# A change to a kernel

A Trainium2 kernel in raw Bass. Each change is traced through the code before it is run; then its result is given, and at the end why.

## The inputs

From the reference program:

~~~python
D_MODEL = 1024
BATCH = 1
SEQ = 256
DEPTH = 2
EPS = 1e-6
ROPE_THETA = 10000.0
D_FF = 2816
GDN_HEADS = 4
GDN_DK = 128
GDN_DV = 128
GDN_CONV = 4
GDN_CHUNK = 64
RET_HEADS = 4
RET_DK = 64
RET_DV = 128
RET_CHUNK = 64
DIL_HEADS = 4
DIL_DH = 128
DIL_PATTERNS = ((128, 1), (512, 4), (2048, 16))
DIFF_HEADS = 4
DIFF_DK = 64
DIFF_DV = 128
Q_BLOCK = 128
GDN_QK_W = GDN_HEADS * GDN_DK
GDN_V_W = GDN_HEADS * GDN_DV
GDN_CONV_W = 2 * GDN_QK_W + GDN_V_W
RET_QK_W = RET_HEADS * RET_DK
RET_V_W = RET_HEADS * RET_DV
IN0_SPLITS = (GDN_CONV_W, GDN_V_W, GDN_HEADS, GDN_HEADS, RET_QK_W, RET_QK_W, RET_V_W, RET_V_W)
IN0_W = sum(IN0_SPLITS)
MIX0_W = GDN_V_W + RET_V_W
DIL_W = DIL_HEADS * DIL_DH
DIFF_QK_W = DIFF_HEADS * 2 * DIFF_DK
DIFF_V_W = DIFF_HEADS * DIFF_DV
IN1_SPLITS = (DIL_W, DIL_W, DIL_W, DIFF_QK_W, DIFF_QK_W, DIFF_V_W)
IN1_W = sum(IN1_SPLITS)
MIX1_W = DIL_W + DIFF_V_W
N_EVEN = (DEPTH + 1) // 2
N_ODD = DEPTH // 2
MIX_WIDTH = 1024
A_GROUPS = 4
CHUNK = 128
def setup_inputs(seed=0):
    out = dict(first_inputs(seed))
    for name, value in second_inputs(seed + 1).items():
        if name != "x":
            out[name + "_2"] = value
    return out
def setup_inputs(seed=0):
    import zlib
    import numpy as np
    out = dict(_drawn_inputs(seed))
    spreads = {}
    factors = {'l1_lambda_k1': 8.271,
     'l1_lambda_k2': 7.46,
     'sgu_ln_b_2': 3.824,
     'rwkv_w2_2': 3.825,
     'nsa_cmp_pos_k_2': 8.0,
     'moe_router_b_2': 4.307,
     'l0_ffn2_norm': 2.779,
     'l1_ffn2_norm': 2.936,
     'rwkv_k_k_2': 2.763,
     'rwkv_gn_b_2': 3.156,
     'nsa_cmp_pos_v_2': 2.91,
     'l1_ffn1_norm': 4.294,
     'l1_mix_norm': 3.362,
     'l1_diff_norm': 3.317}
    for name, (base, spread) in spreads.items():
        noise = np.random.default_rng([zlib.crc32(name.encode()), seed]).standard_normal(out[name].shape)
        drawn = base * np.exp(spread * noise) if base else spread * noise
        out[name] = jnp.asarray(drawn.astype(out[name].dtype))
    for name, factor in factors.items():
        out[name] = (out[name] * factor).astype(out[name].dtype)
    return out
~~~

## The kernel

This version passes the check below. Parts that the changes do not touch are left out, as marked.

~~~python
import math
from contextlib import ExitStack
import numpy as np
import concourse.bass as bass
from concourse import mybir
F32 = mybir.dt.float32
F32R = mybir.dt.float32r
BF16 = mybir.dt.bfloat16
ACT = mybir.ActivationFunctionType
ALU = mybir.AluOpType
AX = mybir.AxisListType
P = 128
SEQ, D_MODEL, D_FF = 256, 1024, 2816
TT = SEQ // P
# ... lines 15 to 19 left out
SLOTS = 3
PART = STEP // 3
TURN = 6
# ... lines 23 to 74 left out
def network_kernel(nc, x_in, stream, columns_in, rows_in, tables_in, gains_in, out, marks):
    ctx = ExitStack()
    with ctx:
# ... lines 78 to 157 left out
        norm, ffn, delta, attn = (stages[n] for n in ("norm", "ffn", "delta", "attention"))
        rwkv, sparse, moe, proj, inverse = (stages[n] for n in ("rwkv", "sparse", "moe", "proj", "inverse"))
        def after(label):
            name, n = marks.get(label, ("norm_tensor", 1))
            return progress[name].sem, n
        bank_of, bank_order = {}, []
        def open_bank(pe, label):
            n = len(bank_order)
            bank_of[label] = n % 8
            bank_order.append(label)
            if n >= 8 and bank_order[n - 8] is not None:
                pe.wait_ge(*after(f"used {bank_order[n - 8]}"))
            return psum[:, n % 8, :]
# ... lines 171 to 176 left out
        def skip_banks(position):
            while len(bank_order) % 8 != position:
                bank_order.append(bank_order[len(bank_order) - 8])
        def bank(label):
            return psum[:, bank_of[label], :]
        def open_pair(pe, label):
            if len(bank_order) % 8 == 7:
                skip_banks(0)
# ... lines 185 to 224 left out
        def wait_split(pe, g):
            pe.wait_ge(lo_ready, 2 * g + 2)
            pe.wait_ge(lo_last_ready, g + 1)
# ... lines 228 to 238 left out
        def three_passes(pe, out_, w, x, first, last):
            pe.matmul(out_, w[0], x[0], start=first, stop=False, skip_group_check=True)
# ... lines 241 to 267 left out
        def norm_vector(dve, n):
# ... lines 269 to 272 left out
            for t, q in places(KT, range(TT)):
                dve.wait_ge(*after(f"norm {n} hi {t} {q}"))
                src = bank(f"norm {n} turn {t} {q}")
                for k in range(4):
                    at = normed(t, q, k)
                    dve.scalar_tensor_tensor(hT_lo[at], src[:, k * P:(k + 1) * P], gain_of(n)[:, q + k:q + k + 1], hT_hi[at].bitcast(F32),
                                             ALU.mult, ALU.subtract).then_inc(*norm.vector(f"norm {n} hT {t} {q}"))
                marks[f"used norm {n} turn {t} {q}"] = marks[f"norm {n} hT {t} {q}"]
# ... lines 281 to 313 left out
        def head_vector(dve, n, pairs=PAIRS):
            hi, lo = operand(n)
            for p in pairs:
                dve.wait_ge(*after(f"norm {n} hi {p}"))
                for i in range(2):
                    k = 2 * p + i
                    dve.scalar_tensor_tensor(lo[:, k, :], head_bank(n, p)[:, i * SEQ:(i + 1) * SEQ], gain_of(n)[:, k:k + 1], hi[:, k, :].bitcast(F32),
                                             ALU.mult, ALU.subtract).then_inc(*norm.vector(f"norm {n} hT {k}"))
                marks[f"used norm {n} turn {p}"] = marks[f"norm {n} hT {2 * p + 1}"]
# ... lines 323 to 363 left out
        def turn_vector(dve, name, stage, tiles, ts=range(TT)):
            for t, q in places(tiles, ts):
                dve.wait_ge(*after(f"{name} hi {t} {q}"))
                at, _ = turned(t, q)
                dve.tensor_tensor(hT_lo[at], four(bank(f"{name} turn {t} {q}")), hT_hi[at].bitcast(F32), ALU.subtract) \
                   .then_inc(*stage.vector(f"{name} hT {t} {q}"))
                marks[f"used {name} turn {t} {q}"] = marks[f"{name} hT {t} {q}"]
# ... lines 371 to 374 left out
        def wait_hT(eng, name, t=TT - 1, k=KT - 1):
            eng.wait_ge(*after(f"{name} hT {t} {k - k % 4}"))
# ... lines 377 to 390 left out
        def proj_tensor(pe, name, g0, kinds, source, tiles=KT, between={}, after_first=None, warm=0, after_tile={}, keep_last=False, begun={}):
            for s, kind, j in proj_tiles(kinds):
# ... lines 393 to 397 left out
                for k in range(KT) if (s, j) not in begun else ():
                    if j == 0 and k in FIRST_OF_PART:
                        wait_hi_part(pe, g, FIRST_OF_PART[k])
                    if isinstance(source, int):
                        if s == 0 and j == 0:
                            pe.wait_ge(*after(f"norm {source} hT {k}"))
# ... lines 404 to 506 left out
        def out_tensor(pe, name, at, tiles=KT, after_first=None, warm=0, turns=2, begun={}):
            g0, into_ffn = first_step[at] + STEPS[NETWORK[at][0]] - OUT_STEPS, NETWORK[at + 1][0] == "ffn"
            if into_ffn:
                skip_banks(2 if begun else 0 if after_first is None else 8 - turns)
# ... lines 511 to 543 left out
        def out_pool(pool, at, first=0):
# ... lines 545 to 548 left out
            for g in range(g0 + first, g0 + OUT_STEPS + 1):
                split_lo_last(pool, g, g)
        def out_vector(dve, name, at, ahead=1):
# ... lines 552 to 555 left out
            for s, kind, j in proj_tiles("k" * OUT_STEPS):
# ... lines 557 to 565 left out
                if into_moe and (s, j) == (2, 0):
                    dve.wait_ge(*after(f"moe square 1 {TT - 1}"))
# ... lines 568 to 594 left out
        def ffn_loop(eng, n, step):
            turns = (n - 2) // TURN
            with eng.Fori(0, turns) as i:
                for u in range(TURN):
                    step(2 + u, TURN * i + 2 + u)
            for s in range(2 + turns * TURN, n):
                step(s, s)
        def ffn_tensor(pe, at):
            n, g0, f0 = STEPS[NETWORK[at][0]], first_step[at], ffn_steps_before[at]
            def up(s, sv, peeled=False):
# ... lines 605 to 612 left out
                def extra(ks):
                    for k in ks:
# ... lines 615 to 619 left out
                for k in range(KT):
# ... lines 621 to 623 left out
                    if peeled and s == 0:
# ... lines 625 to 627 left out
                        pe.wait_ge(*after(f"norm {at} hT {k}"))
# ... lines 629 to 637 left out
            def down(s, sv, first, last):
# ... lines 639 to 642 left out
                if first and after_mixer(at):
# ... lines 644 to 659 left out
                for t, h in [(t, h) for t in range(TT) for h in range(2)]:
                    c = slice(2 * D_MODEL + h * 512, 2 * D_MODEL + (h + 1) * 512)
                    ins = three_passes(pe, psum[:, 2 * t + h, :], [x[:, s % 2, t * P:(t + 1) * P] for x in (act_hi, act_lo)],
                                       [x[:, g % 2, c] for x in (w_hi, w_lo)], first, False)
# ... lines 664 to 751 left out
        class Blocks:
            def __init__(self, A, T, U, Y, AM, low=None):
# ... lines 754 to 762 left out
                self.first, self.T = by_matrix(flat(T)[:, 0:n]), by_place(flat(T)[:, n:2 * n])
# ... lines 764 to 779 left out
        def inverse_vector(dve, name, x, meanwhile=None, begun=False, at_level={}, ahead={}):
# ... lines 781 to 783 left out
            dve.tensor_tensor(x.first[:, :, :], over(table("ident_half"), 8), x.AM[:, :, :], ALU.subtract).then_inc(*inverse.vector(f"{name} T 0"))
# ... lines 785 to 827 left out
        def inverse_scalar(act, name, x, meanwhile=None, at_level={}):
# ... lines 829 to 836 left out
            for l in range(1, LEVELS):
                for h in range(2):
# ... lines 839 to 843 left out
                    act.activation(dst, src, ACT.Copy).then_inc(*inverse.scalar(f"{name} Y {l} {h} kept"))
                    if l < LAST:
                        used_pair(f"{name} Y {l} {h}", f"{name} Y {l} {h} kept")
                    else:
                        marks[f"used {name} Y {l} {h}"] = marks[f"{name} Y {l} {h} kept"]
# ... lines 849 to 861 left out
        def inverse_tensor(pe, name, x, warm=0, meanwhile=None, at_level={}):
# ... lines 863 to 869 left out
            for m, j in blocks(0) + blocks(1):
                ins = block(b[side(j), j, m * HALF:(m + 1) * HALF], x.first[side(j), m, :], ident[side(j), side(j)])
            ins.then_inc(*inverse.tensor(f"{name} turn"))
            b = open_pair(pe, f"{name} moved")
            for m, j in blocks(0) + blocks(1):
                ins = block(b[side(m % 2), j, HALF * (m // 2):HALF * (m // 2 + 1)], ident[side(j), side(j)], x.first[side(j), m, :])
# ... lines 876 to 878 left out
            for l in range(1, LEVELS):
# ... lines 880 to 908 left out
                for h in range(2):
                    b = open_pair(pe, f"{name} dU {l} {h}")
                    pe.wait_ge(*after(f"{name} Y {l} {h} kept"))
# ... lines 912 to 916 left out
        class Stream:
            def __init__(self, name, x, first=0, n=8):
                self.name, self.x, self.n = name, x, n
                self.ms, self.qs = slice(first, first + n), slice(first // 2, (first + n) // 2)
# ... lines 921 to 934 left out
        def turn_products(pe, s):
            x, b = s.x, open_pair(pe, s("turn"))
            pe.wait_ge(*after(s("T 0")))
            for m, j in s.products():
                ins = product(pe, b[side(j), j, s.column(m)], x.first[side(j), m, :], ident[side(j), side(j)])
            ins.then_inc(*inverse.tensor(s("turn")))
            b = open_pair(pe, s("moved"))
            for m, j in s.products():
                ins = product(pe, b[side(m % 2), j, s.place(m)], ident[side(j), side(j)], x.first[side(j), m, :])
# ... lines 944 to 973 left out
        def update_products(pe, s, l):
            x, b = s.x, open_pair(pe, s(f"dU {l}"))
            pe.wait_ge(*after(s(f"Y {l} kept")))
            pe.wait_ge(*after(s(f"T {l - 1}" if l > 1 else "T 0 moved")))
            for m, j in s.products():
                if l < LAST or j == 0:
                    ins = product(pe, b[side(j), m % 2, s.place(m)], x.T[side(m % 2), j, m // 2, :], x.Y[side(m % 2), j, m // 2, :])
            ins.then_inc(*inverse.tensor(s(f"dU {l}")))
# ... lines 982 to 991 left out
        def moved_kept_scalar(act, s):
            act.wait_ge(*after(s("moved")))
            act.activation(s.x.T[:, :, s.qs, :], in_pair(pair(s("moved"))[:, :, s.places()]), ACT.Copy).then_inc(*inverse.scalar(s("T 0 moved")))
            used_pair(s("moved"), s("T 0 moved"))
        def update_vector(dve, s, l):
            x, less = s.x, in_pair(pair(s(f"dU {l}"))[:, :, s.places()])
            dve.wait_ge(*after(s(f"dU {l}")))
            if l == BLOCKS:
                dve.wait_ge(*after(s("clear")))
                for j in (1, 0):
                    dve.tensor_tensor(by_parity(x.full[side(j), s.ms, side(j)]), by_parity(x.U[side(j), s.ms, :]), less[side(j)], ALU.subtract) \
                       .then_inc(*inverse.vector(s(f"U {l} {j}")))
                used_pair(s(f"dU {l}"), s(f"U {l} 0"))
                return
            if l == 1:
                dve.wait_ge(*after(s("used turn 0")))
                dve.wait_ge(*after(s("used turn 1")))
            if l < BLOCKS:
                if l > 1:
                    dve.wait_ge(*after(s(f"U {l - 1}")))
                U = by_parity(x.U[:, s.ms, :])
                dve.tensor_tensor(U, U, less, ALU.subtract).then_inc(*inverse.vector(s(f"U {l}")))
            else:
                dve.tensor_scalar(by_parity(x.full[side(0), s.ms, side(1)]), less[side(0)], -1.0, None, ALU.mult).then_inc(*inverse.vector(s(f"U {l}")))
            used_pair(s(f"dU {l}"), s(f"U {l}"))
        def rows_kept_scalar(act, s, l):
            act.wait_ge(*after(s(f"Y {l}")))
            if l < LAST:
                act.activation(s.x.Y[:, :, s.qs, :], in_pair(pair(s(f"Y {l}"))[:, :, s.places()]), ACT.Copy).then_inc(*inverse.scalar(s(f"Y {l} kept")))
                used_pair(s(f"Y {l}"), s(f"Y {l} kept"))
            else:
                act.activation(s.x.Y[:, 0, s.qs, :], bank(s(f"Y {l}"))[:, s.places()].rearrange("p (q c) -> p q c", c=HALF), ACT.Copy) \
                   .then_inc(*inverse.scalar(s(f"Y {l} kept")))
                marks[f"used {s(f'Y {l}')}"] = marks[s(f"Y {l} kept")]
        def back_kept_scalar(act, s, l):
            act.wait_ge(*after(s(f"back {l}")))
            if l < BLOCKS:
                act.activation(s.x.T[:, :, s.qs, :], in_pair(pair(s(f"back {l}"))[:, :, s.places()]), ACT.Copy).then_inc(*inverse.scalar(s(f"T {l}")))
                used_pair(s(f"back {l}"), s(f"T {l}"))
            else:
                act.activation(s.x.T[:, 0, s.qs, :], bank(s(f"back {l}"))[:, s.places()].rearrange("p (q c) -> p q c", c=HALF), ACT.Copy) \
                   .then_inc(*inverse.scalar(s(f"T {l}")))
                marks[f"used {s(f'back {l}')}"] = marks[s(f"T {l}")]
        def back_kept_vector(dve, s, l):
            dve.wait_ge(*after(s(f"back {l}")))
            if l < BLOCKS:
                dve.tensor_copy(s.x.T[:, :, s.qs, :], in_pair(pair(s(f"back {l}"))[:, :, s.places()])).then_inc(*inverse.vector(s(f"T {l}")))
                used_pair(s(f"back {l}"), s(f"T {l}"))
            else:
                dve.tensor_copy(s.x.T[:, 0, s.qs, :], bank(s(f"back {l}"))[:, s.places()].rearrange("p (q c) -> p q c", c=HALF)) \
# ... lines 1042 to 1050 left out
        def begin_vector(dve, s):
            x = s.x
            dve.wait_ge(*inverse.vector.so_far())
            dve.tensor_tensor(x.first[:, s.ms, :], over(table("ident_half"), s.n), x.AM[:, s.ms, :], ALU.subtract).then_inc(*inverse.vector(s("T 0")))
# ... lines 1055 to 1064 left out
        with Arena() as take:
# ... lines 1066 to 1069 left out
            d_k = take("d_k", [P, 4, P])
# ... lines 1071 to 1074 left out
            d_vn = take("d_vn", [P, 4, P])
            d_s1 = take("d_s1", [P, 4, P])
# ... lines 1077 to 1108 left out
        def delta_tensor(pe, at):
            g0 = first_step[at]
            def squared_norms(which, s):
                pe.wait_ge(*after(f"delta square {s}"))
# ... lines 1113 to 1116 left out
            def turns(ts, q):
                for t in ts:
                    b = open_bank(pe, f"delta turn {t} {q}")
                    pe.wait_ge(*after(f"delta {'kept' if q else 'gated'} {t}"))
                    for k in range(q, q + 4):
                        ins = pe.transpose(b[:, (k - q) * P:(k - q + 1) * P], O[:, t, k * P:(k + 1) * P], ident)
                    ins.then_inc(*delta.tensor(f"delta turn {t} {q}"))
# ... lines 1124 to 1148 left out
            def token_rows(i, name, c):
                b = open_bank(pe, f"delta tok {name} {c}")
                pe.wait_ge(*after(f"delta silu {DELTA_T - 1}"))
                for h in range(4):
                    ins = pe.transpose(b[:, h * P:(h + 1) * P], d_chunk(i + h, c), ident)
                ins.then_inc(*delta.tensor(f"delta tok {name} {c}"))
# ... lines 1155 to 1170 left out
            def retention_outputs(t):
                b = open_bank(pe, f"delta ro {t}")
                pe.wait_ge(*after(f"used delta rs {HEADS - 1}"))
                for h in range(HEADS):
                    for j in range(t + 1):
                        first = t * P if j == 0 else SEQ
                        ins = pe.matmul(b[:, h * P:(h + 1) * P], d_st[:, h, first:first + P],
# ... lines 1178 to 1180 left out
            proj_tensor(pe, "delta", g0, D_KINDS, at, between={DELTA_T + 2: decay_rows},
                        after_tile={(DELTA_T + 1, 0): lambda: squared_norms((2, 3, 0, 1), 2),
                                    (DELTA_T + 4, 0): keys_with_keys,
                                    (DELTA_T + 5, 0): lambda: turn_products(pe, d_both)})
            queries_with_keys(0)
            level_products(pe, x, 1)
            queries_with_keys(1)
            update_products(pe, x, 1)
            level_products(pe, y, 1)
            retention_turns()
            level_products(pe, x, 2)
            update_products(pe, y, 1)
            token_rows(8, "v", 0)
            update_products(pe, x, 2)
            level_products(pe, y, 2)
            retention_scores((0, 1))
            level_products(pe, x, 3)
            update_products(pe, y, 2)
            retention_scores((2, 3))
            update_products(pe, x, 3)
            level_products(pe, y, 3)
            token_rows(4, "k", 0)
            level_products(pe, x, 4)
            update_products(pe, y, 3)
            retention_outputs(0)
            update_products(pe, x, 4)
            level_products(pe, y, 4)
            retention_outputs(1)
            level_products(pe, x, 5)
            update_products(pe, y, 4)
            update_products(pe, x, 5)
            level_products(pe, y, 5)
            level_products(pe, x, 6)
            update_products(pe, y, 5)
            update_products(pe, x, 6)
            level_products(pe, y, 6)
            g = g0 + len(D_KINDS)
            w = [x[:, g % 2, :].rearrange("p (k c) -> p k c", k=KT) for x in (w_hi, w_lo)]
            def out_part(t, ks, first=False, last=False):
                for k in ks:
                    ins = three_passes(pe, bank(f"delta out 0 {t}")[:, 0:COLS], [x[:, k, t * P:(t + 1) * P] for x in (hT_hi, hT_lo)],
                                       [x[:, k, 0:COLS] for x in w], first and k == ks[0], last and k == ks[-1])
                return ins
            def with_state(i, name):
                b = open_bank(pe, f"delta {name}")
# ... lines 1226 to 1265 stand in the diff
            out_part(0, range(6, KT))
            turns((0,), 0)
            pe.wait_ge(*after("delta hT 1 4"))
            out_part(1, range(4, KT), first=True)
            out_tensor(pe, "delta", at, after_first=lambda: turns((1,), 0), begun={(0, t): lambda t=t: rest(t) for t in range(TT)})
        def delta_scalar(act, at):
            def does(label, *args, **kw):
                act.activation(*args, **kw).then_inc(*delta.scalar(label))
            def activate(s):
                mine = slice(3 * s, 3 * s + 3)
                act.wait_ge(*after(f"delta conv {s}"))
                does(f"delta silu {s}", d_qkv[:, mine, :], d_qkv[:, mine, :], ACT.Silu)
                if 3 * s < 8:
                    mine = slice(3 * s, min(3 * s + 3, 8))
                    act.wait_ge(*after(f"delta silu {s}"))
                    does(f"delta square {s}", d_square[:, mine, :], d_qkv[:, mine, :], ACT.Square)
            def inverse_roots():
                for q in (2, 3, 0, 1):
                    act.wait_ge(*after(f"delta ss {q}"))
                    scale, bias = (float(P), two_eps) if q < 2 else (1.0, eps)
                    does(f"used delta ss {q}", d_square[:, 2 * q:2 * q + 2, :], bank(f"delta ss {q}").rearrange("p (c t) -> p c t", c=2),
                         ACT.Ln, bias=bias, scale=scale)
                for q in (2, 3, 0, 1):
                    act.wait_ge(*after(f"used delta ss {q}"))
                    does(f"delta root {q}", d_square[:, 2 * q:2 * q + 2, :], d_square[:, 2 * q:2 * q + 2, :], ACT.Exp, scale=-0.5)
            def decays():
                wait_proj(act, "delta", D_KINDS, [DELTA_T])
                does("delta beta", by_chunk(d_beta), d_tok[:, :, B_:B_ + 4], ACT.Sigmoid)
                does("delta ea", d_ea[:, 0:4], row("a_log"), ACT.Exp)
                act.wait_ge(*after("delta neg"))
                does("delta e", d_e, d_neg, ACT.Exp)
                act.wait_ge(*after("delta e"))
                does("delta ln", d_ln, d_e, ACT.Ln, bias=1.0)
            between = {s + 2: lambda s=s: activate(s) for s in range(DELTA_T)}
            del between[DELTA_T + 1]
            def decay_matrices():
                act.wait_ge(*after("delta diff"))
                does("delta D", d_D[:, :, :], d_D[:, :, :], ACT.Exp, scale=-1.0)
                does("delta DT", d_qk[:, :, :], d_qk[:, :, :], ACT.Exp)
                does("delta egc", d_egc, d_gc, ACT.Exp)
# ... lines 1306 to 1310 left out
            def token_rows(name, c, dst, factor):
                act.wait_ge(*after("delta beta"))
                act.wait_ge(*after("delta kdec"))
                act.wait_ge(*after(f"delta tok {name} {c}"))
                for h in range(4):
                    does(f"used delta tok {name} {c}", dst[:, h, :], bank(f"delta tok {name} {c}")[:, h * P:(h + 1) * P], ACT.Copy,
                         scale=factor[:, h:h + 1])
# ... lines 1318 to 1327 left out
            def retention_square():
                act.wait_ge(*after("used delta ro 1"))
                does("delta ret square", d_ret_square[:, :, :], O[:, :, 512:1024], ACT.Square)
# ... lines 1331 to 1335 left out
                does(f"delta hi {t} {q}", hT_hi[turned(t, q)[0]], four(bank(f"delta turn {t} {q}")), ACT.Copy)
            def kept(label, dst):
                act.wait_ge(*after(label))
                does(f"used {label}", dst[:, :, :], four(bank(label)), ACT.Copy)
            def square(t, label, src):
                act.wait_ge(*after(label))
                does(f"delta o square {t}", d_out_square[:, t, :], src, ACT.Square)
            def root(t):
                act.wait_ge(*after(f"delta o sum {t}"))
                does(f"delta o root {t}", d_rms[:, 4 * t:4 * t + 4], d_sum[:, 4 * t:4 * t + 4], ACT.Sqrt, scale=1.0 / P, bias=eps)
            g = first_step[at] + len(D_KINDS)
            x, y = d_streams
            act.wait_ge(*after(f"delta {DELTA_T + 5} last"))
            turn_kept_scalar(act, d_both)
            alike("T 0 moved", "used turn 0")
            rows_kept_scalar(act, x, 1)
            rows_kept_scalar(act, y, 1)
            retention_turns()
            rows_kept_scalar(act, x, 2)
            back_kept_scalar(act, x, 1)
            token_rows("v", 0, d_rhs, d_beta[:, 0:4])
            rows_kept_scalar(act, y, 2)
            gates("delta z", Z)
            split_hi(act, g, g, (2,))
            rows_kept_scalar(act, x, 3)
            back_kept_scalar(act, x, 2)
            rows_kept_scalar(act, y, 3)
            gates("delta rg", RG)
            token_rows("k", 0, d_k, d_kdec[:, 0:4])
            rows_kept_scalar(act, x, 4)
            back_kept_scalar(act, x, 3)
            retention_output(0)
            rows_kept_scalar(act, y, 4)
            split_hi(act, g, g, (0, 1))
            retention_output(1)
            rows_kept_scalar(act, x, 5)
            back_kept_scalar(act, x, 4)
            retention_square()
            rows_kept_scalar(act, y, 5)
            rows_kept_scalar(act, x, 6)
            back_kept_scalar(act, x, 5)
# ... lines 1377 to 1388 stand in the diff
            root(1)
            split_hi(act, g + 1, g + 1, (0,))
            turned_hi(1, 0)
            split_hi(act, g + 1, g + 1, (1, 2))
            out_scalar(act, at, "delta", "delta o", delta, ahead=2, turned=lambda: None)
        def delta_pool(pool, at):
            proj_pool(pool, first_step[at], len(D_KINDS), lasts=range(DELTA_T + 1))
            x, y = d_streams
            level_pool(pool, x, 1)
            level_pool(pool, y, 1)
            pool.wait_ge(*after(f"delta {DELTA_T + 5} last"))
            clear_pool(pool, d_both)
            alike("clear")
            for l in range(2, LAST):
                level_pool(pool, x, l)
                level_pool(pool, y, l)
            out_pool(pool, at, first=1)
        def delta_vector(dve, at):
            def does(label, op, *args, wait=None):
                op(*args).then_inc(*delta.vector(label))
            def settle():
                dve.wait_ge(*delta.vector.so_far())
            def square_sums(t):
                dve.wait_ge(*after(f"delta o square {t}"))
                does(f"delta o sum {t}", dve.tensor_reduce, d_sum[:, 4 * t:4 * t + 4], d_out_square[:, t, :].rearrange("p (h d) -> p h d", d=P), AX.X, ALU.add)
            def normalise(t, src):
                mine = slice(4 * t, 4 * t + 4)
                dve.wait_ge(*after(f"delta o root {t}"))
                does(None, dve.reciprocal, d_rms[:, mine], d_rms[:, mine])
                settle()
                for h in range(4):
                    c = slice(h * P, (h + 1) * P)
                    does(f"delta gated {t}", dve.scalar_tensor_tensor, O[:, t, c], src[:, c], d_rms[:, 4 * t + h:4 * t + h + 1],
                         d_tok[:, t, Z + h * P:Z + (h + 1) * P], ALU.mult, ALU.mult)
            def weighted_gate():
                dve.wait_ge(*after("delta z"))
                for t in range(TT):
                    z = four(d_tok[:, t, Z:Z + 512])
                    does(None, dve.tensor_tensor, z, z, over(row("gdn_norm"), 4), ALU.mult)
            def retention_sums():
                dve.wait_ge(*after("delta ret square"))
                does("delta ret sum", dve.tensor_reduce, d_ret_sum, d_ret_square.rearrange("p t (h d) -> p (t h) d", d=P), AX.X, ALU.add)
            def retention_gated():
                dve.wait_ge(*after("delta ret root"))
                does(None, dve.reciprocal, d_ret_rms, d_ret_rms)
                dve.wait_ge(*after("delta rg"))
                settle()
                for t in range(TT):
                    for h in range(4):
                        y = O[:, t, 512 + h * P:512 + (h + 1) * P]
                        does(f"delta kept {t}", dve.scalar_tensor_tensor, y, y, d_ret_rms[:, 4 * t + h:4 * t + h + 1],
                             d_tok[:, t, RG + h * P:RG + (h + 1) * P], ALU.mult, ALU.mult)
            def turned_lo(t, q):
                dve.wait_ge(*after(f"delta hi {t} {q}"))
                at_ = turned(t, q)[0]
                does(f"delta hT {t} {q}", dve.tensor_tensor, hT_lo[at_], four(bank(f"delta turn {t} {q}")), hT_hi[at_].bitcast(F32), ALU.subtract)
                marks[f"used delta turn {t} {q}"] = marks[f"delta hT {t} {q}"]
# ... lines 1446 to 1518 left out
                rope(0)
                does(None, dve.tensor_tensor, d_qk[:, :, :], d_qk[:, :, :], over(table("incl_t"), 8), ALU.mult)
                does("delta fade", dve.scalar_tensor_tensor, d_fade, d_beta, -1.0, d_egc, ALU.mult, ALU.mult)
            def queries_with_keys(c):
                settle()
                dve.wait_ge(*after(f"delta kq {c}"))
                m = d_qk[:, 4 * c:4 * c + 4, :]
                does(f"used delta kq {c}", dve.tensor_tensor, m, m, four(bank(f"delta kq {c}")), ALU.mult)
            def retention_scores(hs):
                for h in hs:
                    dve.wait_ge(*after(f"delta rs {h}"))
                    does(f"used delta rs {h}", dve.tensor_tensor, d_st[:, h, :], bank(f"delta rs {h}")[:, 0:3 * P],
                         table("ret")[:, 3 * P * h:3 * P * (h + 1)], ALU.mult)
            g = first_step[at] + len(D_KINDS)
            between = {s + 1: lambda s=s: convolve(s) for s in range(DELTA_T - 1)}
            between[DELTA_T], between[DELTA_T + 2] = biased, differences
            later = {DELTA_T + 1: lambda: convolve(DELTA_T - 1), DELTA_T + 2: wide_decays, DELTA_T + 3: beside, DELTA_T + 4: products}
            proj_copies_vector(dve, "delta", at, D_KINDS, d_place, between, later=later, lasts=range(DELTA_T + 1))
            x, y = d_streams
            rope(1)
            dve.wait_ge(*after(f"delta {DELTA_T + 5} last"))
            turn_kept_vector(dve, d_both)
            alike("used turn 1")
            queries_with_keys(0)
            update_vector(dve, x, 1)
            queries_with_keys(1)
            update_vector(dve, y, 1)
            update_vector(dve, x, 2)
            back_kept_vector(dve, y, 1)
            retention_scores((0, 1))
            update_vector(dve, y, 2)
            retention_scores((2, 3))
            update_vector(dve, x, 3)
            back_kept_vector(dve, y, 2)
            update_vector(dve, y, 3)
            split_lo_last(dve, g, g)
            update_vector(dve, x, 4)
            back_kept_vector(dve, y, 3)
            weighted_gate()
            update_vector(dve, y, 4)
            update_vector(dve, x, 5)
# ... lines 1560 to 1577 stand in the diff
            square_sums(0)
            normalise(0, bank("delta o 0"))
            marks["used delta o 0"] = marks["delta gated 0"]
            settle()
            dve.wait_ge(*after("delta o 1"))
            does("delta o", dve.tensor_tensor, O[:, 1, 0:512], O[:, 1, 0:512], bank("delta o 1"), ALU.add)
            marks["used delta o 1"] = marks["delta o"]
            turned_lo(0, 0)
            square_sums(1)
            normalise(1, O[:, 1, 0:512])
            split_lo(dve, g + 1, g + 1, (0,))
            turned_lo(1, 0)
            split_lo(dve, g + 1, g + 1, (1,))
            out_vector(dve, "delta", at, ahead=2)
        UNIT = 3 * P
        def blocks(ap):
            return ap.rearrange("p u (b c) -> p (u b) c", c=P)
        def softmax_head_vector(dve, stage, name, S, units, scale, bias, small):
            for i, u in enumerate(units):
                dve.wait_ge(*after(f"{u}"))
                dve.scalar_tensor_tensor(S[:, i, :], bank(u)[:, 0:UNIT], scale, bias, ALU.mult, ALU.add) \
                   .then_inc(*stage.vector(f"used {u}"))
            dve.wait_ge(*stage.vector.so_far())
            dve.tensor_reduce(small.rearrange("p u b -> p (u b)"), blocks(S), AX.X, ALU.max).then_inc(*stage.vector())
            dve.wait_ge(*stage.vector.so_far())
            dve.tensor_tensor(small[:, :, 1], small[:, :, 1], small[:, :, 2], ALU.max).then_inc(*stage.vector())
            dve.wait_ge(*stage.vector.so_far())
            dve.tensor_scalar(small[:, :, 0:2], small[:, :, 0:2], -1.0, None, ALU.mult).then_inc(*stage.vector(f"{name} max"))
        ident_bf16 = ident.bitcast(BF16).rearrange("p (c two) -> p c two", two=2)[:, :, 1]
        bias_bf16 = table("bias").bitcast(BF16).rearrange("p (b c two) -> p b c two", c=P, two=2)[:, :, :, 1]
        def masked_max_vector(dve, stage, name, units, scale, small):
            for i, u in enumerate(units):
                dve.wait_ge(*after(f"{u}"))
                dve.tensor_reduce(small[:, i, :], bank(u)[:, 0:UNIT].rearrange("p (b c) -> p b c", c=P), AX.X, ALU.max).then_inc(*stage.vector())
            dve.wait_ge(*stage.vector.so_far())
            dve.tensor_tensor(small[:, :, 1], small[:, :, 1], small[:, :, 2], ALU.max).then_inc(*stage.vector())
            dve.wait_ge(*stage.vector.so_far())
            dve.tensor_scalar(small[:, :, 0:2], small[:, :, 0:2], -scale, None, ALU.mult).then_inc(*stage.vector(f"{name} max"))
        def masked_exp_scalar(act, stage, name, units, S, scale, less, sums):
            act.wait_ge(*after(f"{name} max"))
            for i, u in enumerate(units):
# ... lines 1619 to 1674 left out
        def attention_tensor(pe, at):
# ... lines 1676 to 1730 left out
            out_tensor(pe, "attn", at, after_first=lambda: turn(1, 4), turns=1, warm=4)
        def attention_scalar(act, at):
# ... lines 1733 to 1746 left out
            def square(t):
                act.wait_ge(*after(f"used attn o {DIFF} {t}"))
                does(f"attn square {t}", a_T[:, 2 * t:2 * t + 2, :].rearrange("p h t -> p (h t)"), O[:, t, 512:1024], ACT.Square)
            def root(t):
                act.wait_ge(*after(f"attn square sum {t}"))
# ... lines 1752 to 1758 left out
            square(0)
            act.activation(warm[:, :], eps, ACT.Sqrt)
            root(0)
            square(1)
# ... lines 1763 to 1772 left out
        def attention_vector(dve, at):
# ... lines 1774 to 1817 left out
            def square_sum(t):
                dve.wait_ge(*after(f"attn square {t}"))
                does(f"attn square sum {t}", dve.tensor_reduce, a_small[:, 8 + 4 * t:12 + 4 * t],
# ... lines 1821 to 1913 left out
        def sparse_tensor(pe, at):
# ... lines 1915 to 1940 left out
            def turn_units(i, skipping=0):
                for u in range(4 * i, 4 * i + 4):
                    if skipping and len(bank_order) % 8 == bank_of["sparse o 0"]:
                        skip_banks((bank_of["sparse o 1"] + 1) % 8)
# ... lines 1945 to 2015 left out
            skip_banks(bank_of["sparse pt 8"])
# ... lines 2017 to 2033 left out
            def out_part(t, ks, first=False, last=False):
                for k in ks:
                    ins = three_passes(pe, bank(f"sparse out 0 {t}")[:, 0:COLS], [x[:, k, t * P:(t + 1) * P] for x in (hT_hi, hT_lo)],
                                       [x[:, k, 0:COLS] for x in w], first and k == ks[0], last and k == ks[-1])
                return ins
            for t in range(TT):
# ... lines 2040 to 2042 left out
                out_part(t, range(4, KT), first=True)
            def rest(t):
                pe.wait_ge(*after("used sparse o 0"))
                out_part(t, range(0, 2))
                pe.wait_ge(*after("used sparse o 1"))
                return out_part(t, range(2, 4), last=True)
# ... lines 2049 to 2230 left out
        with Arena() as take:
# ... lines 2232 to 2237 left out
            for first in (early, late) if (first_step[out_at] + RWKV_K + RWKV_T) % 2 == 0 else (late, early):
                first()
# ... lines 2240 to 2287 left out
        def rwkv_tensor(pe, at):
# ... lines 2289 to 2300 left out
            def key_norms():
                b = open_bank(pe, "rwkv kn")
                pe.wait_ge(*after("rwkv kk square"))
# ... lines 2304 to 2382 left out
            def right_side(half, c):
# ... lines 2384 to 2386 left out
                else:
                    pe.wait_ge(*after(f"rwkv s1 {half} 1"))
# ... lines 2389 to 2431 left out
            update_products(pe, a, 1)
# ... lines 2433 to 2436 left out
            update_products(pe, a, 2)
# ... lines 2438 to 2440 left out
            update_products(pe, a, 3)
            level_products(pe, a, 4)
            update_products(pe, b, 1)
            key_rows()
            update_products(pe, a, 4)
# ... lines 2446 to 2448 left out
            update_products(pe, b, 2)
            matrix(1, "R")
            update_products(pe, a, 5)
# ... lines 2452 to 2454 left out
            update_products(pe, b, 3)
            right_side(0, 0)
            update_products(pe, a, 6)
            level_products(pe, b, 4)
            solved(0, 0)
            update_products(pe, b, 4)
# ... lines 2461 to 2463 left out
            update_products(pe, b, 5)
# ... lines 2465 to 2468 left out
            update_products(pe, b, 6)
            result(0, 1)
            right_side(1, 0)
            skip_banks(5)
# ... lines 2473 to 2482 left out
            out_tensor(pe, "rwkv", at, after_first=lambda: turn(1, 4), turns=1, warm=6)
        def rwkv_scalar(act, at):
            def does(label, *args, **kw):
                act.activation(*args, **kw).then_inc(*rwkv.scalar(label))
            def gates():
# ... lines 2488 to 2494 left out
                does("rwkv kk square", r_e2[:, :, :], r_kk[:, :, :], ACT.Square)
# ... lines 2496 to 2630 left out
            def turns():
                for t, q in ((0, 0), (1, 0), (0, 4)):
                    turn(t, q)
                split_hi(act, g + 1, g + 1, (0,), freed="rwkv y 0 1")
                root(1, 1)
                split_hi(act, g + 1, g + 1, (1, 2), freed="rwkv y 0 1")
                turn(1, 4)
            out_scalar(act, at, "rwkv", "used rwkv sgu 0", rwkv, ahead=2, turned=turns)
# ... lines 2639 to 2677 left out
        def rwkv_vector(dve, at):
# ... lines 2679 to 2752 left out
            def keys():
# ... lines 2754 to 2756 left out
                dve.wait_ge(*after("rwkv kk square"))
# ... lines 2758 to 2805 left out
            def state(half):
                dve.wait_ge(*after(f"rwkv ds {half}"))
                for ti in range(2):
                    does(f"rwkv s1 {half} {ti}", dve.scalar_tensor_tensor, r_s1[:, ti, :], bank(f"rwkv ds {half}")[:, ti * P:(ti + 1) * P],
                         r_f[:, 2 * half + ti:2 * half + ti + 1], table("pair_ones"), ALU.mult, ALU.mult)
                marks[f"used rwkv ds {half}"] = marks[f"rwkv s1 {half} 1"]
# ... lines 2812 to 2820 left out
            def turn(t, q):
                dve.wait_ge(*after(f"rwkv hi {t} {q}"))
                place, _ = turned(t, q)
                does(f"rwkv hT {t} {q}", dve.tensor_tensor, hT_lo[place], four(bank(f"rwkv turn {t} {q}")), hT_hi[place].bitcast(F32), ALU.subtract)
                marks[f"used rwkv turn {t} {q}"] = marks[f"rwkv hT {t} {q}"]
# ... lines 2826 to 2831 left out
            update_vector(dve, a, 1)
# ... lines 2833 to 2835 left out
            update_vector(dve, a, 2)
            masked(0, "R")
            decayed(1)
            update_vector(dve, a, 3)
            masked(0, "B")
            group_mean()
            update_vector(dve, b, 1)
            update_vector(dve, a, 4)
            masked(1, "L")
            update_vector(dve, b, 2)
            update_vector(dve, a, 5)
            masked(1, "R")
            group_scale()
            update_vector(dve, b, 3)
            masked(1, "B")
            update_vector(dve, a, 6)
            update_vector(dve, b, 4)
            state(0)
            update_vector(dve, b, 5)
            result(0, 0)
            variances(0, 0)
            update_vector(dve, b, 6)
# ... lines 2858 to 2920 left out
        def router_tensor(pe, ks, first=False):
            b = open_bank(pe, "moe logits") if first else bank("moe logits")
            for k in ks:
# ... lines 2924 to 2936 left out
        def route_scalar(act, n):
            g0 = moe_first - OUT_STEPS
            def square(s, t):
                c = out_piece(s)
                act.wait_ge(*after(f"x {n} {t} {c.stop // P - 1}"))
                act.activation(m_squared[:, t, c], X[:, t, c], ACT.Square, scale=D_MODEL ** -0.5,
                               accum_out=m_squares[:, s, t:t + 1]).then_inc(*moe.scalar(f"moe square {s} {t}"))
# ... lines 2944 to 2946 left out
            def root(t):
                act.wait_ge(*after(f"moe square 2 {t}"))
# ... lines 2949 to 2953 left out
            for t in range(TT):
                square(0, t)
# ... lines 2956 to 2958 left out
            for t in range(TT):
                square(1, t)
# ... lines 2961 to 2965 left out
            square(2, 0)
# ... lines 2967 to 2969 left out
            square(2, 1)
# ... lines 2971 to 3054 left out
        def unit(m):
            e, s = divmod(m, EXPERT_STEPS)
            first = m - s % 2
            return -(-EXPERT_STEPS // 2) * e + s // 2, [f for f in (first, first + 1) if f < EXPERT_STEPS * (e + 1)]
# ... lines 3059 to 3081 left out
        def moe_tensor(pe, at):
# ... lines 3083 to 3089 left out
            both, first = m_rank.rearrange("p t e -> p (t e)"), over(m_rank[:, 0, :], 2)
            pe.matmul(b[:, 0:2 * EXPERTS], table("upper"), both, start=True, stop=False, skip_group_check=True)
            pe.matmul(b[:, EXPERTS:3 * EXPERTS].rearrange("p (o e) -> p o e", o=2), ones, first, start=False, stop=False, skip_group_check=True)
# ... lines 3093 to 3096 left out
        def experts_tensor(pe, at, tiles):
            f0 = ffn_steps_before[at]
            def piece(q, p, first=False):
# ... lines 3100 to 3102 left out
                if p >= 2 or not first:
# ... lines 3104 to 3190 left out
            def last_chunks():
                e = EXPERTS - 1
                pe.wait_ge(chunk_added, ADDED_BEFORE_LAST)
                for h in range(2):
                    for y, ready in ((y_hi, y_hi_ready), (y_lo, y_ready)):
                        pe.wait_ge(ready, 2 * tiles * e + tiles * (h + 1))
# ... lines 3197 to 3242 left out
        def experts_scalar(act, at, tiles):
            f0 = ffn_steps_before[at]
            def piece(q, p):
# ... lines 3246 to 3251 left out
                else:
                    ks = 512 // (n * P)
                    ins = act.activation(gathered(mx_hi, tiles, place, slice(what[1], what[1] + ks), n), b.rearrange("p (k s) -> p k s", k=ks), ACT.Copy)
# ... lines 3255 to 3395 left out
        def experts_vector(dve, at, tiles):
            f0 = ffn_steps_before[at]
            def piece(q, p):
# ... lines 3399 to 3402 left out
                else:
                    ks = 512 // (n * P)
                    ins = dve.tensor_copy(gathered(mx_lo, tiles, place, slice(what[1], what[1] + ks), n), b.rearrange("p (k s) -> p k s", k=ks))
# ... lines 3406 to 3476 left out
        MIXERS = {"delta": {"tensor": delta_tensor, "scalar": delta_scalar, "vector": delta_vector, "pool": delta_pool},
                  "attention": {"tensor": attention_tensor, "scalar": attention_scalar, "vector": attention_vector,
                                "pool": attention_pool},
                  "rwkv": {"tensor": rwkv_tensor, "scalar": rwkv_scalar, "vector": rwkv_vector, "pool": rwkv_pool},
                  "sparse": {"tensor": sparse_tensor, "scalar": sparse_scalar, "vector": sparse_vector, "pool": sparse_pool}}
# ... lines 3482 to 3565 left out
        def _(sp):
# ... lines 3567 to 3588 left out
            turns = max(moe_first // SLOTS - 1, 0)
            with sp.Fori(0, turns) as i:
                for s in range(SLOTS):
                    load(SLOTS + s, SLOTS * i + SLOTS + s, SLOTS * i + s)
            for g in range(SLOTS * (turns + 1), moe_first):
# ... lines 3594 to 3598 left out
            for t in range(TT):
                for h, ready in ((1, last_half_ready), (0, first_half_ready)):
                    if (t, h) != (TT - 1, 0):
                        sp.wait_ge(ready, t + 1)
# ... lines 3603 to 3760 left out
~~~

## The check

Each version is built for the chip and then run in the instruction-level simulator with its race detector on. The run must end, and the outputs must be finite and agree with the reference within bounds. A version can fail by a data race, a semaphore race, a deadlock, NaN or inf, wrong values, a read of memory that it has not written, or a refusal by the build. The simulator fills memory that was never written with NaN and refuses most reads of bytes that still belong to an earlier tile.

## Change 1, to the kernel above

~~~diff
--- before.py
+++ after.py
@@ -1226,40 +1226,42 @@
                 for h in range(4):
                     ins = pe.matmul(b[:, h * P:(h + 1) * P], d_chunk(i + h, 1), d_s1[:, h, :], start=True, stop=True)
                 ins.then_inc(*delta.tensor(f"delta {name}"))
-            for c in range(2):
-                if c == 1:
-                    pe.wait_ge(*after("used delta s1"))
-                    with_state(4, "ks")
-                    with_state(0, "qs")
+            def values_solved(c, ready):
                 b = open_bank(pe, f"delta vn {c}")
                 pe.wait_ge(*after(f"delta{c} U {LAST}"))
-                pe.wait_ge(*after("delta rhs 1" if c else "used delta tok v 0"))
+                pe.wait_ge(*after(ready))
                 for h in range(4):
                     ins = pe.matmul(b[:, h * P:(h + 1) * P], d_U[:, 4 * c + h, :], d_rhs[:, h, :], start=True, stop=True)
                 ins.then_inc(*delta.tensor(f"delta vn {c}"))
-                if c == 0:
-                    update_products(pe, y, 6)
-                    token_rows(8, "v", 1)
-                    b = open_bank(pe, "delta s1")
-                    pe.wait_ge(*after(f"used delta vn {c}"))
-                    pe.wait_ge(*after("used delta tok k 0"))
-                    for h in range(4):
-                        ins = pe.matmul(b[:, h * P:(h + 1) * P], d_k[:, h, :], d_vn[:, h, :], start=True, stop=True)
-                    ins.then_inc(*delta.tensor("delta s1"))
-                    turns((0, 1), 4)
-                if c == 1:
-                    skip_banks(0)
-                    for t in range(TT):
-                        open_bank(pe, f"delta out 0 {t}")
-                    wait_split(pe, g)
-                    pe.wait_ge(*after("delta hT 0 4"))
-                    out_part(0, range(4, 6), first=True)
+            def chunk_outputs(c):
                 b = open_bank(pe, f"delta o {c}")
-                if c == 1:
-                    pe.wait_ge(*after(f"used delta vn {c}"))
+                pe.wait_ge(*after(f"used delta vn {c}"))
                 for h in range(4):
                     ins = pe.matmul(b[:, h * P:(h + 1) * P], d_qk[:, 4 * c + h, :], d_vn[:, h, :], start=True, stop=True)
                 ins.then_inc(*delta.tensor(f"delta o {c}"))
+            values_solved(0, "used delta tok v 0")
+            update_products(pe, y, 6)
+            b = open_bank(pe, "delta s1")
+            pe.wait_ge(*after("used delta vn 0"))
+            pe.wait_ge(*after("used delta tok k 0"))
+            for h in range(4):
+                ins = pe.matmul(b[:, h * P:(h + 1) * P], d_k[:, h, :], d_vn[:, h, :], start=True, stop=True)
+            ins.then_inc(*delta.tensor("delta s1"))
+            token_rows(8, "v", 1)
+            pe.wait_ge(*after("used delta s1"))
+            with_state(4, "ks")
+            chunk_outputs(0)
+            turns((0,), 4)
+            values_solved(1, "delta rhs 1")
+            with_state(0, "qs")
+            turns((1,), 4)
+            skip_banks(0)
+            for t in range(TT):
+                open_bank(pe, f"delta out 0 {t}")
+            wait_split(pe, g)
+            pe.wait_ge(*after("delta hT 0 4"))
+            out_part(0, range(4, 6), first=True)
+            chunk_outputs(1)
             def rest(t):
                 pe.wait_ge(*after(f"delta hT {t} 0"))
                 return out_part(t, range(0, 4), last=True)
@@ -1377,12 +1379,12 @@
             retention_root()
             rows_kept_scalar(act, y, 6)
             kept("delta vn 0", d_vn)
+            kept("delta s1", d_s1)
             token_rows("v", 1, d_v, d_beta[:, 4:8])
-            kept("delta s1", d_s1)
+            square(0, "delta o 0", bank("delta o 0"))
             turned_hi(0, 4)
+            kept("delta vn 1", d_vn)
             turned_hi(1, 4)
-            square(0, "delta o 0", bank("delta o 0"))
-            kept("delta vn 1", d_vn)
             root(0)
             turned_hi(0, 0)
             square(1, "delta o", O[:, 1, 0:512])
@@ -1560,18 +1562,19 @@
             back_kept_vector(dve, y, 4)
             split_lo(dve, g, g, (0,))
             update_vector(dve, y, 5)
-            retention_sums()
             update_vector(dve, x, 6)
             back_kept_vector(dve, y, 5)
+            retention_sums()
+            update_vector(dve, y, 6)
+            retention_gated()
             split_lo(dve, g, g, (1,))
-            retention_gated()
-            update_vector(dve, y, 6)
-            turned_lo(0, 4)
+            dve.wait_ge(*after("used delta tok v 1"))
             dve.wait_ge(*after("delta ks"))
             for h in range(4):
                 does("used delta ks", dve.scalar_tensor_tensor, d_rhs[:, h, :], bank("delta ks")[:, h * P:(h + 1) * P], d_fade[:, 4 + h:5 + h],
                      d_v[:, h, :], ALU.mult, ALU.add)
             marks["delta rhs 1"] = marks["used delta ks"]
+            turned_lo(0, 4)
             dve.wait_ge(*after("delta qs"))
             does("used delta qs", dve.tensor_tensor, four(O[:, 1, 0:512]), four(bank("delta qs")), wide(d_egc[:, 4:8], P), ALU.mult)
             turned_lo(1, 4)
~~~

### Trace

1. Hunks in order.
- `delta_tensor`: the loop over `c` becomes `values_solved`, `chunk_outputs` and a flat order. Banks now open as vn 0, the pair dU 6 of y, s1, tok v 1, ks, o 0, turn 0 4, vn 1, qs, turn 1 4, then `skip_banks(0)`, out 0 0, out 0 1, o 1. The `used delta vn 0` wait is added before o 0.
- `delta_scalar`: `kept("delta s1")` moves ahead of `token_rows("v", 1)`; `square(0)` moves ahead of `turned_hi(0, 4)`; `kept("delta vn 1")` lies between the two turns. Touches `d_s1`, `d_v`, `d_out_square`, `d_vn`, `hT_hi`.
- `delta_vector`: `retention_sums` moves after `back_kept_vector(y, 5)`; `update_vector(y, 6)` moves before `retention_gated`; `split_lo (1,)` and `turned_lo(0, 4)` move later; a wait on `used delta tok v 1` is new.

2. Does the bank count shift later users? Before: vn 0, pair, tok, s1, two turns, o 0, ks, qs, vn 1, that is 11 banks. After: 1 + 2 + 1 + 1 + 1 + 1 + 1 + 1 + 1 + 1 = 11. The pair is still second, so a skip for position 7 falls at the same place. `skip_banks(0)` therefore adds the same number of entries and all later positions stay.

3. Whose release does each bank await? Call vn 0 index 0. The printed kept functions show single banks for Y 6 and back 5, and pairs for dU. Absent a position-7 skip, indices -8,-7 are x's level 6, -6,-5 dU 5 of y, -4,-3 dU 6 of x, and -2,-1 y's level 6. The body of `level_products` is left out, so the order inside a level is not known.
- s1 (3) follows dU 5 of y; tok v 1 (4) and ks (5) follow dU 6 of x. Both updates precede `retention_sums` on the vector queue.
- o 0 (6) and turn 0 4 (7) follow y's level 6: `rows_kept_scalar(act, y, 6)` and `back_kept_vector(dve, y, 5)`.
- vn 1 (8) follows vn 0, released by `kept("delta vn 0", d_vn)`.
- qs (9) and turn 1 4 (10) follow dU 6 of y, released by `update_vector(dve, y, 6)`.
A pair skip would only move these to neighbouring labels of the same tail. None of the releases needs a tensor instruction issued after the bank that waits for it.

4. What about out 0 0, out 0 1 and o 1 after the skip? Their predecessors can be any of s1 to turn 1 4. The slowest release is `marks["used delta o 0"] = marks["delta gated 0"]`. It needs `root(0)`, `turned_hi(1, 4)` and `turned_lo(1, 4)`; turn 1 4 has been issued before the out banks open. `normalise(0)` precedes the vector's wait for `delta o 1`, so there is no circle.

5. Does the moved `retention_sums` deadlock the scalar queue? Scalar `retention_root()` needs the sum, and stands before `rows_kept_scalar(y, 6)`. The vector must first finish update x 6 and back 5 of y. Update x 6 needs Y 6 and T 5 of x, both kept by scalar lines above `retention_root`. Back 5 of y comes from `level_products(pe, y, 6)`, issued before vn 0. Then `update_vector(y, 6)` needs dU 6, which needs Y 6 kept after the root; the root needs only `retention_sums`, now earlier on the vector. The direction is consistent: sums, root, Y 6 kept, dU 6, update.

6. The rest of the cross-engine chain, walked once. The scalar keeps vn 0; PE runs s1; the scalar keeps s1; PE has issued tok v 1 and passes `used delta s1` into ks. The scalar copies tok v 1. PE runs o 0, on which `square(0)` waits. Turn 0 4 waits `delta kept 0`, which `retention_gated` signals before the vector waits for tok v 1 and ks. rhs 1 follows; PE's vn 1 proceeds on it and on `delta1 U {LAST}`, already issued. qs and turn 1 4 follow, and scalar and vector consume hi 0 4, vn 1, hi 1 4 and hi 0 4, qs, hi 1 4 in a matching order. It terminates.

7. `d_vn` is overwritten by `kept("delta vn 1", d_vn)`. Could o 0 or s1 still be reading? Both are issued before vn 1 on PE, and the Trainium skill's tensor-engine page says matmuls start and complete in program order; the scalar waits for the vn 1 semaphore. In addition `square(0)` waited for o 0 itself. In the other direction, o 0 and o 1 go through `pe.wait_ge(*after(f"used delta vn {c}"))`.

8. `d_rhs` is rewritten by the vector while vn 0 might read it. The write waits `delta ks`, which follows `used delta s1`, s1 and `used delta vn 0`; ordered. Its input `d_v` is covered by `dve.wait_ge(*after("used delta tok v 1"))`, which replaces the order that `turned_lo(0, 4)` used to supply through hi 0 4. Four activations share that label; whether `after` gives the last count rests on the stage helper, whose lines are left out, but `used delta tok v 0` rests on the same helper.

9. qs lost its own adjacent wait on `used delta s1`. The wait before ks is earlier on the same PE queue and covers both reads of `d_s1`. The bytes are written by `kept("delta s1", d_s1)` under that label.

10. o 0 formerly stood behind the waits for `delta kept`. Which line now orders `d_qk[:, 0:4]`, written by `queries_with_keys(0)` on the vector? The kq 0 bank was opened long before, and PE reuses each of eight banks in turn only after `used delta kq 0`; dozens of banks intervene. So that order stands without the kept wait, and kq 1 likewise.

11. `square(0)` now writes `d_out_square` without turn 1 4 behind it. Its allocation, and any byte sharing with other tensors, is left out. If it shares with `d_ret_square`, the scalar passed `retention_root`, which the visible chain places after the sum. Its reader, `square_sums(0)`, waits for `delta o square 0`. Sharing with other buffers cannot be decided from the printed lines.

12. In-place retention rows: `retention_gated` rewrites `O[:, t, 512:1024]` after the root, after the sum, after the square's read. The turns read these after `delta kept {t}`. The qs write covers `O[:, 1, 0:512]`, a disjoint range. `settle()` still precedes the add of o 1.

13. Weights: `split_lo` parts (0,) and (1,) keep their order, so lo counts keep their meaning, and the second stands before the ks wait; `wait_split(pe, g)` is met. `wait_ge(*after("delta hT 0 4"))` still guards the first `out_part`.

14. Weighing: operands, engines and shapes are the old ones; no new memory is taken. No circle, unordered reuse or unwritten read appeared. The riskiest access is the rewriting of `d_vn` by kept vn 1 just after o 0, closed by the vn 1 wait with in-order PE completion. The remaining doubt is the hidden placement of `d_out_square`. The forecast is a pass.

Verdict before the run: it passes the check (chance of passing: 83 in 100).

### Result

The version passed the check.

## Why change 1 passed

A near version failed with a data race:

~~~text
RaceCondition: Single-core race (core 0)
READ(d_v) without proper synchronization with prior op WRITE(d_v) which is Activation instruction #241, but this READ is only synchronized with Activation instructions through #240.
Prior Instruction I-16652 : ACT Activation wait:S[delta_tensor]>=24 out=[dt.float32@d_v_set:[[512, 128], [1, 128]]] in=[dt.float32@psum_set+3072:[[4096, 128], [1, 128]], 0, dt.float32@d_small_set+4:[[128, 128], [1, 1]], 0] func=ActivationFunctionType.Copy  update:S[delta_scalar]++1
[cut]
~~~

From that version to this one:

~~~diff
--- before.py
+++ after.py
@@ -1569,4 +1569,5 @@
             retention_gated()
             split_lo(dve, g, g, (1,))
+            dve.wait_ge(*after("used delta tok v 1"))
             dve.wait_ge(*after("delta ks"))
             for h in range(4):
~~~

The easiest place to break was the vector's read of `d_v` when it builds `d_rhs`. In the kernel before the change, `turned_lo(0, 4)` stood ahead of that read. Its wait on `delta hi 0 4` is met by a scalar instruction issued after `token_rows("v", 1, d_v, d_beta[:, 4:8])`, so it covered the writes of `d_v`. The change moves `turned_lo(0, 4)` behind the read. What is left, `dve.wait_ge(*after("delta ks"))`, reaches no later scalar instruction than the one that the tensor engine's wait on `used delta s1` names, and `kept("delta s1", d_s1)` now stands directly before the `d_v` copies.

The near version lacks `dve.wait_ge(*after("used delta tok v 1"))`. Its message says just this: the write of `d_v` is Activation instruction #241, while the read is synchronized only through #240. By the code's order, #240 is most likely the last instruction of `kept("delta s1")` and #241 the first of the four copies. The restored wait names the label of those copies, so the passing version orders the read.

The rule comes from the code and the message: a wait covers another engine only up to the increment that it, or the waits it inherits, names.

On a chip. No chip run of this version is shown, and a pass in the simulator leaves that open.

The trace in hindsight. The forecast was right. Step 8 decided it: it names the added wait and says that it "replaces the order that `turned_lo(0, 4)` used to supply", which the near version's message confirms. Recounted: 11 banks before and 11 after. Step 9 misstates the old code when it says that qs "lost its own adjacent wait": before the change one wait on `used delta s1` stood ahead of ks and served qs behind it as well, and the same is true after; its conclusion that this wait covers both reads holds.

Step 14 ranks the rewrite of `d_vn` as riskiest, whereas the near run shows that `d_v` was the delicate access; the trace had closed both.

Step 8's label count and step 11's sharing of `d_out_square` rested on left-out lines; the pass settles both for the simulator. Step 4 left the predecessors open. The message's `psum_set+3072` with 512 words to a bank puts tok v 1 in bank 6, so out 0 0, out 0 1 and o 1 follow o 0, turn 0 4 and vn 1.

To carry over. When a reordering moves a consumer's wait past a read, list every compute write on another engine that the wait covered, and check that the waits left ahead of the read, or the waits they inherit, name an increment of that engine at or after the last of them, on a compute instruction or a drain.
